# A change to a kernel

A Trainium2 kernel in raw Bass for eight cores. Each change is traced through the code before it is run; then its result is given, and at the end why.

## The inputs

From the reference program:

~~~python
D_MODEL = 2048
BATCH = 4
SEQ = 4096
DEPTH = 1
N_META = 16
ROPE_THETA = 10000.0
NORM_EPS = 1e-6
DA_HEADS = 4
DA_HEAD_DIM = 128
DA_V_DIM = 2 * DA_HEAD_DIM
DA_Q_WIDTH = DA_HEADS * 2 * DA_HEAD_DIM
DA_V_WIDTH = DA_HEADS * DA_V_DIM
Q_BLOCK = 128
RET_HEADS = 4
RET_QK_DIM = 256
RET_V_DIM = 256
RET_QK_WIDTH = RET_HEADS * RET_QK_DIM
RET_V_WIDTH = RET_HEADS * RET_V_DIM
CHUNK = 128
D_FF = 4 * D_MODEL
IN_WIDTH = 2 * DA_Q_WIDTH + DA_V_WIDTH + 2 * RET_QK_WIDTH + 2 * RET_V_WIDTH + 2 * D_MODEL
kernel_name = 'hybrid_diffattn_retention_gated_block'
def setup_inputs(seed: int = 0) -> dict:
    key = jax.random.key(seed)
    ks = jax.random.split(key, 16)
    f32 = jnp.float32
    def w(k, shape, fan_in):
        return jax.random.normal(k, shape, f32) * fan_in ** -0.5
    def gain(k, shape):
        return 1.0 + 0.02 * jax.random.normal(k, shape, f32)
    return {
        'x': jax.random.normal(ks[0], (BATCH, SEQ, D_MODEL), f32),
        'meta_tokens': jax.random.normal(ks[1], (N_META, D_MODEL), f32),
        'norm1_g': gain(ks[2], (DEPTH, D_MODEL)),
        'w_in': w(ks[3], (DEPTH, D_MODEL, IN_WIDTH), D_MODEL),
        'lam_q1': 0.1 * jax.random.normal(ks[4], (DEPTH, DA_HEAD_DIM), f32),
        'lam_k1': 0.1 * jax.random.normal(ks[5], (DEPTH, DA_HEAD_DIM), f32),
        'lam_q2': 0.1 * jax.random.normal(ks[6], (DEPTH, DA_HEAD_DIM), f32),
        'lam_k2': 0.1 * jax.random.normal(ks[7], (DEPTH, DA_HEAD_DIM), f32),
        'da_subln_g': gain(ks[8], (DEPTH, DA_V_DIM)),
        'w_pa': w(ks[9], (DEPTH, DA_V_WIDTH, D_MODEL), DA_V_WIDTH),
        'w_pr': w(ks[10], (DEPTH, RET_V_WIDTH, D_MODEL), RET_V_WIDTH),
        'w_o': w(ks[11], (DEPTH, D_MODEL, D_MODEL), D_MODEL),
        'norm2_g': gain(ks[12], (DEPTH, D_MODEL)),
        'w_up': w(ks[13], (DEPTH, D_MODEL, D_FF), D_MODEL),
        'w_down': w(ks[14], (DEPTH, D_FF, D_MODEL), D_FF),
        'normf_g': gain(ks[15], (D_MODEL,)),
    }
~~~

## The kernel

This version passes the check below. Parts that the changes do not touch are left out, as marked.

~~~python
import contextlib
import math
import numpy as np
import concourse.bass as bass
import concourse.mybir as mybir
from concourse.bass_utils import run_bass_kernel_spmd
F32 = mybir.dt.float32
BF16 = mybir.dt.bfloat16
AF = mybir.ActivationFunctionType
ALU = mybir.AluOpType
AXX = mybir.AxisListType.X
D = 2048
NOWN = 2048
# ... lines 14 to 16 left out
EPS = 1e-6
# ... lines 18 to 25 left out
C_NH = C_EP + 4
# ... lines 27 to 32 left out
SEQN = {key: n for n, key in enumerate(SEQ)}
# ... lines 34 to 36 left out
NST = 3
# ... lines 38 to 155 left out
def first_steps():
    eng, dur, need, rank, main = {}, {}, {}, {}, []
    size = {}
    def add(op, engine, length, after, prio=5, kb=0):
        eng[op], dur[op], need[op], rank[op] = engine, length, [a for a in after if a is not None], prio
        size[op] = kb
# ... lines 162 to 208 left out
        after = GATE_AFTER.get(b, ("gg", b - 3, 3, 1))
        add(("lg", b), "POOL", 1.2, [after], 1, 2048)
    last_rope = []
    def rope(br, p, hd, ti):
        n = 1.0 if ti != META else 0.35
        table = ("lr",) if ti == META else ("lt", SEQN[(br, hd, ti)])
        mm = ("d" if br == "da" else "r") + p
        for b in range(2):
            add(("rm", br, p, hd, ti, b), "DVE", 1.45 * n, [(mm, hd, ti, b), table] + last_rope[-1:], 3)
        after = [("rm", br, p, hd, ti, 0), ("rm", br, p, hd, ti, 1)]
# ... lines 219 to 274 left out
    def recurrence(hd, j):
        before = ("uu", hd, j - 1, 3) if j else ("uu", hd, META, 0)
        for cc in range(4):
# ... lines 278 to 289 left out
            rz = [("rz", (4 * hd + j - 1) // 4, (4 * hd + j - 1) % 4)] if 4 * hd + j > 0 else []
# ... lines 291 to 324 left out
    for b in range(NGB):
        for j in range(4):
            for q in range(2):
                n = 8 * b + 2 * j + q
                pe_main(("gg", b, j, q), 3.5, [("lg", b), ("lx", SEQN[("da", 3, 2 * j)])])
                prev = [("sh", (n - 2) // 8, (n - 2) // 2 % 4, (n - 2) % 2)] if n >= 2 else [("b4", 3, 3, 3), ("rz", 3, 3), ("kw",) + ROTS[-1], ("kw",) + ROTS[-2]]
                add(("sg", b, j, q), "ACT", 0.65, [("gg", b, j, q)] + prev, 4)
                prev = [("ss", (n - 4) // 8, (n - 4) // 2 % 4, (n - 4) % 2)] if n >= 4 else [("rz", 3, 3), ("kw",) + ROTS[-1], ("kw",) + ROTS[-2]]
                add(("sh", b, j, q), "DVE", 0.45, [("sg", b, j, q)] + prev, 4)
                add(("ss", b, j, q), "SP", 0.1, [("sh", b, j, q)], 1, 128)
    cum = [0.0]
    for op in main:
        cum.append(cum[-1] + dur[op])
    for hd in range(4):
        first = cum[mark[(hd, 2)]]
        if hd < 3:
            last = cum[mark[("da", hd + 1)]] - 14.0
        else:
            last = cum[mark[("ret", 4)]] + 230.0
        costs = [0.4 + width(i, g) / 512.0 for i, g in GROUPS]
        tot, acc, at = sum(costs), 0.0, 0
        for k, (i, g) in enumerate(GROUPS):
            goal = first + (last - first) * acc / tot
# ... lines 348 to 355 left out
            old = [("s3",) + divmod(bn - NST, 16), ("f4",) + divmod(bn - NST, 16)] if bn >= NST else []
            old += [("c2",) + divmod(bn - NST, 16) + (len(ATT[(bn - NST) % 16]) - 1,)] if bn >= NST else []
            for c in range(2):
                add(("qk", hd, i, g, c), "PE", 0.24 + (0.12 if g == 0 else 0.0), tiles + [main[at]], 6)
                add(("mn", hd, i, g, c), "DVE", 0.1 + 0.62 * w, [("qk", hd, i, g, c)] + old, 1)
                wr = [("tr", ohd) + GROUPS[ok]] if n >= NR else []
                add(("ex", hd, i, g, c), "ACT", 0.3 + 0.62 * w, [("mn", hd, i, g, c)] + wr + old, 1)
        av_n = 0
        for i in range(16):
# ... lines 365 to 369 left out
            for g in range(G):
# ... lines 371 to 376 left out
                add(("tr", hd, i, g), "PE", 0.26, [("c2", hd, i, g)], 1)
                add(("at", hd, i, g), "ACT", 0.15 + 0.5 * w, [("tr", hd, i, g)] + back(2, "av"), 1)
                wr = [("f4",) + divmod(bn - 2, 16)] if bn >= 2 and g == 0 else []
                add(("av", hd, i, g), "PE", 0.48, [("at", hd, i, g)] + [("vc", hd, t, 0 if t == META else 3) for t in kt_tiles(i, g)] + wr, 1)
            two = [("tt",) + divmod(bn - 2, 16)] if bn >= 2 else []
            add(("f1", hd, i), "ACT", 0.65, [("av", hd, i, g) for g in range(G)] + two, 1)
            add(("f3", hd, i), "POOL", 0.9, [("f1", hd, i)], 0)
            add(("f4", hd, i), "DVE", 0.55, [("f3", hd, i)], 1)
            add(("tt", hd, i), "PE", 0.13, [("f4", hd, i)], 2)
            o = 4 * hd + i // 4
# ... lines 387 to 394 stand in the diff
    if k in ("dk", "dq", "rk", "rq"):
        return [("rm", "da" if k[0] == "d" else "ret", k[1]) + op[1:]]
    if k == "rg":
        return [("th",) + op[1:], ("gm",) + op[1:]]
    if k == "qk":
# ... lines 400 to 402 left out
    return [({"nt": "nv", "dv": "vc", "rv": "vs", "rt": "tc", "ru": "uu", "tr": "at", "tt": "ot", "ra": "am", "rc": "rx",
              "gg": "sg"}[k],) + op[1:]]
def first_plan():
    eng, dur, need, rank, main, size = first_steps()
    left = {op: len(set(a)) for op, a in need.items()}
    users = {op: [] for op in need}
    for op, a in need.items():
        for b in set(a):
            users[b].append(op)
    seq = {op: n for n, op in enumerate(need)}
    end, free = {}, {e: 0.0 for e in ("PE", "ACT", "DVE", "POOL", "SP")}
# ... lines 414 to 417 left out
    bank, plan, dma = {}, [], 0.0
    def release(op, t):
        waiting[eng[op]].append((t, rank[op], seq[op], op))
# ... lines 421 to 432 left out
    while len(plan) < total:
        best = None
        for e in ("ACT", "DVE", "POOL", "SP"):
# ... lines 436 to 444 left out
        for x in waiting["PE"]:
            if x[3] not in mainpos or mainpos[x[3]] == nextmain:
                pc.append((max(free["PE"], x[0], 0.0 if x[3][0] == "av" else bt), x[1], x[2], x))
# ... lines 448 to 475 left out
class Waits:
# ... lines 477 to 480 left out
    def wait_ge(self, sem, value):
        if self.most.get(id(sem), 0) < value:
            self.most[id(sem)] = value
            self.flush()
            self.held = (sem, value)
# ... lines 486 to 489 left out
    def on(self, ins):
        if self.held is not None:
            ins._wait_ge(*self.held)
            self.held = None
        return ins
    def dma(self, out, in_):
        self.flush()
        return self.h.dma_start(out=out, in_=in_)
def build():
# ... lines 499 to 508 left out
    gb_d = dram("gb", [128, 3, D], F32, "ExternalInput")
# ... lines 510 to 514 left out
    w_o = dram("w_o", [8, 128, 4096], F32, "ExternalInput")
# ... lines 516 to 519 left out
    oaT_d = dram("oaT_d", [128, 8, NOWN], BF16, "Internal")
    orrT_d = dram("orrT_d", [128, 8, NOWN], BF16, "Internal")
    sig_d = dram("sig_d", [32, 4, 128, 512], BF16, "Internal")
    h1_d = dram("h1_d", [NOWN, D], F32, "Internal")
    h2_d = dram("h2_d", [NOWN, D], F32, "Internal")
    hnT_d = dram("hnT_d", [128, 16, NOWN], BF16, "Internal")
    plan, bank, _, _ = first_plan()
    with contextlib.ExitStack() as gs:
        def sem(name):
            return gs.enter_context(nc.semaphore(name))
# ... lines 530 to 532 left out
        top = {"o": base}
        def tile(name, shape, dt):
            n = int(np.prod(shape[1:])) * (4 if dt is F32 else 2)
            off = top["o"]
            top["o"] = off + (n + 31) // 32 * 32
            assert top["o"] <= nc.sbuf_usable_end, (name, top["o"])
            return nc.alloc_sbuf_tensor_at("sb_" + name, shape, dt, offset=off)
        def area(size, after=None):
# ... lines 541 to 552 left out
        negh = cst[:, C_NH:C_NH + 1]
        a_w0 = area(8192)
        a_w5 = area(8192)
        a_w1 = area(8192)
        a_kv = area(4096 + 16448 + 16896 + 8192 + 20480)
        a_lo = area(32768)
        a_hi = area(32768)
        a_xw = area(32768)
        a_att = area(10464)
        a_rm = area(1152)
        a_ret = area(5184)
        a_rq = area(4096)
# ... lines 565 to 660 left out
        s_gs = [sem("d_gsg%d" % i) for i in range(4)]
        s_mz = sem("d_mz")
        s_oat, s_ort, s_la, s_lo = sem("d_oat"), sem("d_ort"), sem("d_la"), sem("d_lo")
# ... lines 664 to 842 left out
        def act_first(h, w):
            w.wait_ge(s_cst, 16)
            for op in plan:
# ... lines 846 to 863 left out
                elif k == "vs":
# ... lines 865 to 872 left out
                    w.on(h.activation(out=rvb[rbuf(ti)][:, cc, :], in_=PS[bank[("rv", hd, ti, cc)]][:, 0:256], func=AF.Copy,
                                      scale=cst[:, zc:zc + 1])).then_inc(S["vs"], 1)
                elif k == "tc":
# ... lines 876 to 881 left out
                    dst, src = rkt[rbuf(ti)][:, :, :], pv.rearrange("p (c d) -> p c d", c=4)
                    if ti == META:
                        dst, src = rkt[rbuf(ti)][:, 0, :], pv[:, 0:256]
# ... lines 885 to 918 left out
                elif k == "ex":
# ... lines 920 to 926 left out
                    w.on(h.activation(out=pr[slot(hd, i, g)][:, c, 0:wd], in_=PS[bank[("qk", hd, i, g, c)]][:, 0:wd], func=AF.Exp,
                                      scale=-1.0, bias=mn[i % NST][:, c, g:g + 1],
# ... lines 929 to 937 left out
                elif k == "c1":
# ... lines 939 to 944 left out
                    w.on(h.activation(out=p1[gnum(hd, i, g) % 2][:, 0:wd], in_=pr[slot(hd, i, g)][:, 0, 0:wd], func=AF.Copy,
                                      scale=ab[i % NST][:, 0, g:g + 1])).then_inc(S["c1"], 1)
# ... lines 947 to 999 left out
        def dve_first(h, w):
            w.wait_ge(s_cst, 16)
            for op in plan:
# ... lines 1003 to 1026 left out
                elif k == "rm":
# ... lines 1028 to 1036 left out
                    else:
                        nq = SEQN[(br, hd, ti)]
                        w.wait_ge(s_rt[nq % 2], 16 * (nq // 2 + 1))
                        wd, cos, sin = 512, rt[nq % 2][:, 0, :], rt[nq % 2][:, 1, :]
                    mm = ("d" if br == "da" else "r") + p
# ... lines 1042 to 1044 left out
                    if br == "da" and p == "q":
                        w.on(h.scalar_tensor_tensor(out=by_cos[:, 0:wd], in0=ps, scalar=SC, in1=cos, op0=ALU.mult, op1=ALU.mult))
                        w.on(h.scalar_tensor_tensor(out=by_sin[:, 0:wd], in0=ps, scalar=SC, in1=sin, op0=ALU.mult,
                                                    op1=ALU.mult)).then_inc(S["rm"], 1)
                    else:
                        w.on(h.tensor_tensor(out=by_cos[:, 0:wd], in0=ps, in1=cos, op=ALU.mult))
                        w.on(h.tensor_tensor(out=by_sin[:, 0:wd], in0=ps, in1=sin, op=ALU.mult)).then_inc(S["rm"], 1)
                elif k == "vc":
                    _, hd, ti, cc = op
                    w.wait_ge(*done(("av", hd - 1) + last_g if hd else ("nt", 32, 1)))
# ... lines 1055 to 1057 left out
                elif k == "gm":
# ... lines 1059 to 1063 left out
                    w.on(h.scalar_tensor_tensor(out=sg[:, cc, :], in0=thb[:], scalar=1.0, in1=PS[bank[("rg", hd, ti, cc)]][:, 0:256],
                                                op0=ALU.add, op1=ALU.mult)).then_inc(S["gm"], 1)
                elif k == "am":
# ... lines 1067 to 1071 left out
                    w.on(h.tensor_tensor(out=smk[cc % 2][:], in0=PS[bank[("ra", hd, j, cc)]][:, 0:256], in1=rtab, op=ALU.mult)).then_inc(S["am"], 1)
# ... lines 1073 to 1086 left out
                elif k == "b4":
# ... lines 1088 to 1090 left out
                    w.on(h.scalar_tensor_tensor(out=onb[cc % 2][:], in0=PS[bank[("rb", hd, j, cc)]][:, 0:256], scalar=rst[cc % 2][:, 2:3],
                                                in1=sg[:, cc, :], op0=ALU.mult, op1=ALU.mult)).then_inc(S["b4"], 1)
# ... lines 1093 to 1098 left out
                elif k == "s1":
# ... lines 1100 to 1102 left out
                    w.on(h.tensor_reduce(out=sst[i % NST][:, 0:2], in_=mn[i % NST][:, :, 0:G], axis=AXX, op=ALU.min)).then_inc(S["s1"], 1)
                elif k == "s3":
# ... lines 1105 to 1118 left out
                    w.on(h.tensor_scalar(out=ab[q][:, 1, 0:G], in0=wg[q][:, 1, 0:G], scalar1=sst[q][:, 5:6], scalar2=neglam[:, 0:1],
                                         op0=ALU.mult, op1=ALU.mult)).then_inc(S["s3"], 1)
                elif k == "c2":
# ... lines 1122 to 1125 left out
                    w.on(h.scalar_tensor_tensor(out=P_[:, 0, 0:wd], in0=P_[:, 1, 0:wd], scalar=ab[i % NST][:, 1, g:g + 1],
                                                in1=p1[gnum(hd, i, g) % 2][:, 0:wd], op0=ALU.mult, op1=ALU.add)).then_inc(S["c2"], 1)
                elif k == "f4":
                    _, hd, i = op
                    w.wait_ge(*done(("f3", hd, i)))
                    w.on(h.scalar_tensor_tensor(out=oab[i % 2][:], in0=PS[KO + i % 2][:, 0:256], scalar=sst[i % NST][:, 0:1], in1=gs8,
                                                op0=ALU.mult, op1=ALU.mult)).then_inc(S["f4"], 1)
                elif k == "sh":
                    n = num[op] - 1
                    if n >= 4:
                        w.wait_ge(s_gs[n % 4], 16 * (n // 4))
# ... lines 1137 to 1143 left out
        def pool_first(h, w):
# ... lines 1145 to 1148 left out
            for op in plan:
                k = op[0]
                if k == "lw":
# ... lines 1152 to 1158 left out
                    src = w_da[hd, "kvq".index(pc)] if br == "da" else w_ret[hd, "kvqg".index(pc)]
                    w.dma(wsl[s][:, :, :].rearrange("p a c -> p (a c)"), src).then_inc(s_w[s], 16)
                elif k == "lg":
                    b = op[1]
                    w.wait_ge(*done(GATE_AFTER.get(b, ("gg", b - 3, 3, 1))))
                    w.dma(gw[b % 3][:, :, :].rearrange("p a c -> p (a c)"), w_gate[b]).then_inc(s_w[(5, 0, 1)[b % 3]], 16)
                elif k == "n3":
                    c = op[1]
                    w.wait_ge(*done(("n1", c)))
                    w.on(h.tensor_scalar(out=st4[c % NXB][:, 1:2], in0=st4[c % NXB][:, 0:1], scalar1=1.0 / D, scalar2=EPS,
                                         op0=ALU.mult, op1=ALU.add)).then_inc(S["n3"], 1)
                    w.wait_ge(S["n3"], 2 * num[op] - 1)
                    w.on(h.tensor_tensor(out=st4[c % NXB][:, 2:3], in0=st4[c % NXB][:, 1:2], in1=negh, op=ALU.pow)).then_inc(S["n3"], 1)
# ... lines 1172 to 1195 left out
                elif k == "b3":
# ... lines 1197 to 1199 left out
                    w.on(h.tensor_scalar(out=st[:, 1:2], in0=st[:, 0:1], scalar1=4.0 / 256, scalar2=cst[:, C_EP + hd:C_EP + hd + 1],
                                         op0=ALU.mult, op1=ALU.add)).then_inc(S["b3"], 1)
                    w.wait_ge(S["b3"], 2 * num[op] - 1)
                    w.on(h.tensor_tensor(out=st[:, 2:3], in0=st[:, 1:2], in1=negh, op=ALU.pow)).then_inc(S["b3"], 1)
                elif k == "f3":
# ... lines 1205 to 1210 left out
                    w.on(h.tensor_tensor(out=st[:, 0:1], in0=st[:, 7:8], in1=negh, op=ALU.pow)).then_inc(S["f3"], 1)
        def sp_first(h, w):
            w.dma(cst[:], cst_d[:, :]).then_inc(s_cst, 16)
            for op in plan:
                k = op[0]
                if k == "xl":
# ... lines 1217 to 1224 left out
                    if c == 0:
                        w.dma(g1[:], gb_d[:, 0, :]).then_inc(s_g1, 16)
# ... lines 1227 to 1260 left out
                elif k == "kw":
                    _, p, hd, ti = op
                    u = op[1:]
                    w.wait_ge(*done(("av", hd - 1) + last_g if hd else ("nt", 32, 1)))
# ... lines 1265 to 1270 left out
                elif k == "os":
                    _, hd, j = op
                    w.wait_ge(*done(("ot", hd, 4 * j + 3)))
                    w.dma(oaT_d[:, 2 * hd:2 * hd + 2, 512 * j:512 * j + 512], oat[:, :, :]).then_inc(s_oat, 16)
                elif k == "rz":
                    _, hd, j = op
                    w.wait_ge(*done(("rx", hd, j, 3)))
                    w.dma(orrT_d[:, 2 * hd:2 * hd + 2, 512 * j:512 * j + 512], ort[:, :, :]).then_inc(s_ort, 16)
                elif k == "ss":
                    _, blk, j, q = op
                    n = num[("sh", blk, j, q)] - 1
# ... lines 1282 to 1293 stand in the diff
        top["o"] = a_lo
        mlo = tile("mlo", [128, 8, NOWN], BF16)
        assert top["o"] <= a_hi
        top["o"] = a_hi
        mhi = tile("mhi", [128, 8, NOWN], BF16)
        top["o"] = a_w1
# ... lines 1300 to 1305 left out
        top["o"] = a_att
        p_m1 = [tile("pm1%d" % i, [128, 512], F32) for i in range(2)]
        p_m2 = [tile("pm2%d" % i, [128, 512], F32) for i in range(2)]
        s_pw = [sem("d_pw%d" % i) for i in range(2)]
        s_ps = [sem("d_ps%d" % i) for i in range(4)]
        s_ow = [sem("d_ow%d" % i) for i in range(4)]
        M = {k: sem("m_" + k) for k in ("pa", "pr", "m1", "m2", "mo")}
        UNITS = [(k, j, q) for k in range(8) for j in range(4) for q in range(2)]
# ... lines 1314 to 1321 stand in the diff
                    b = 2 * (u % 4) + r
                    if u >= 4:
                        w.wait_ge(M[m], u - 3)
                    else:
                        last = last_on[b]
                        for e in read_by(last) if last[0] != "av" else [("f4",) + last[1:3]]:
                            w.wait_ge(*done(e))
                    for kc in range(8):
                        ins = w.on(h.matmul(PS[b], p_w[k % 2][:, r, kc, q * 128:(q + 1) * 128], src[:, kc, j * 512:(j + 1) * 512],
                                            start=(kc == 0), stop=(kc == 7)))
                    ins.then_inc(M[name], 1)
        def dve_branch(h, w):
            w.wait_ge(*done(("tt", 3, 15)))
            w.wait_ge(s_oat, 16 * 16)
            for u in range(64):
# ... lines 1337 to 1341 left out
                w.on(h.tensor_tensor(out=p_m1[u % 2][:], in0=PS[b], in1=p_s[u % 4][:, 0, :], op=ALU.mult)).then_inc(M["m1"], 1)
                w.wait_ge(M["pr"], u + 1)
                w.on(h.tensor_tensor(out=p_m2[u % 2][:], in0=PS[b + 1], in1=p_s[u % 4][:, 1, :], op=ALU.mult)).then_inc(M["m2"], 1)
        def pool_branch(h, w):
            def weights(k):
                if k >= 2:
                    w.wait_ge(M["pr"], 8 * (k - 1))
                else:
                    w.wait_ge(*done(("gg", 14 + k, 3, 1)))
                w.dma(p_w[k % 2][:, 0, :, :].rearrange("p a c -> p (a c)"), w_pa[k]).then_inc(s_pw[k % 2], 16)
                w.dma(p_w[k % 2][:, 1, :, :].rearrange("p a c -> p (a c)"), w_pr[k]).then_inc(s_pw[k % 2], 16)
            weights(0)
            weights(1)
            for u, (k, j, q) in enumerate(UNITS):
                if j == 0 and q == 0 and 1 <= k < 7:
# ... lines 1357 to 1362 stand in the diff
                w.wait_ge(M["m1"], u + 1)
# ... lines 1364 to 1370 stand in the diff
            for u, (k, j, q) in enumerate(UNITS):
                if u >= 4:
                    w.wait_ge(M["m1"], u - 3)
                    w.wait_ge(M["m2"], u - 3)
                n = 64 + 8 * k + 2 * j + q
                w.wait_ge(s_gs[n % 4], 16 * (n // 4 + 1))
                for r in range(2):
# ... lines 1378 to 1384 stand in the diff
        o_h = [tile("oh%d" % i, [128, D], F32) for i in range(4)]
# ... lines 1386 to 1394 stand in the diff
        s_oT = [sem("d_oT%d" % i) for i in range(2)]
        O = {k: sem("o_" + k) for k in ("mm", "ad", "sq", "pw", "xn", "tr", "e0", "e1")}
        OU = [(c, nb) for nb in range(4) for c in range(4)] + [(c, nb) for c in range(4, 13) for nb in range(4)]
# ... lines 1398 to 1404 stand in the diff
                    w.wait_ge(O["e%d" % half], c)
                else:
                    w.wait_ge(M["m%d" % (half + 1)], 64)
                w.wait_ge(O["xn"], c + 1)
                pv = PS[6 + half].bitcast(BF16)
                for k in range(8):
                    kc = half * 8 + k
                    ins = w.on(h.transpose(pv[:, k * 128:(k + 1) * 128], o_n[c % 2][:, kc * 128:(kc + 1) * 128], ident))
                ins.then_inc(O["tr"], 1)
        def pe_out(h, w):
            for k, (c, nb) in enumerate(OU):
                b = k % 6
                if k >= 6:
                    w.wait_ge(O["ad"], k - 5)
                else:
                    w.wait_ge(M["m%d" % (b % 2 + 1)], 61 + b // 2)
                w.wait_ge(M["mo"], 56 + 2 * (c // 4) + 2)
                for half in range(2):
                    w.wait_ge(s_ow[nb], 32)
                    for kc in range(16):
# ... lines 1425 to 1432 stand in the diff
                w.wait_ge(O["tr"], 2 * (c - 2) + 2)
            else:
                w.wait_ge(M["mo"], 64)
            w.on(h.activation(out=o_n[c % 2][:], in_=o_h[c % 4][:], func=AF.Square, accum_out=o_s[c % 4][:, 0:1])).then_inc(O["sq"], 1)
        def act_evict(h, w, c):
            if c >= 2:
                w.wait_ge(s_oT[c % 2], 16 * (c // 2))
            w.wait_ge(O["tr"], 2 * c + 1)
            pv = PS[6].bitcast(BF16)
            w.on(h.activation(out=o_T[c % 2][:, 0:8, :], in_=pv.rearrange("p (k t) -> p k t", k=8), func=AF.Copy)).then_inc(O["e0"], 1)
# ... lines 1443 to 1447 left out
        def dve_norm(h, w, c):
            w.wait_ge(s_og, 16)
            w.wait_ge(O["pw"], 2 * c + 2)
            w.on(h.scalar_tensor_tensor(out=o_n[c % 2][:], in0=o_h[c % 4][:], scalar=o_s[c % 4][:, 2:3], in1=o_g[:], op0=ALU.mult,
                                        op1=ALU.mult)).then_inc(O["xn"], 1)
        def dve_evict(h, w, c):
            if c >= 2:
                w.wait_ge(s_oT[c % 2], 16 * (c // 2))
            elif c == 0:
                w.wait_ge(M["pa"], 64)
            w.wait_ge(O["tr"], 2 * c + 2)
            pv = PS[7].bitcast(BF16)
            w.on(h.tensor_copy(out=o_T[c % 2][:, 8:16, :], in_=pv.rearrange("p (k t) -> p k t", k=8))).then_inc(O["e1"], 1)
        def dve_out(h, w):
            for k, (c, nb) in enumerate(OU):
                w.wait_ge(s_oin[c % 4], 16 * (c // 4 + 1))
# ... lines 1464 to 1473 stand in the diff
            w.on(h.tensor_scalar(out=s[:, 1:2], in0=s[:, 0:1], scalar1=1.0 / D, scalar2=EPS, op0=ALU.mult, op1=ALU.add)).then_inc(O["pw"], 1)
            w.wait_ge(O["pw"], 2 * c + 1)
            w.on(h.tensor_tensor(out=s[:, 2:3], in0=s[:, 1:2], in1=negh, op=ALU.pow)).then_inc(O["pw"], 1)
        def pool_out(h, w):
            mlp_weights(w, 0)
            mlp_weights(w, 1)
            for c in range(16):
                pool_norm(h, w, c)
# ... lines 1482 to 1490 stand in the diff
                    w.wait_ge(s_oh[c % 4], 16 * (c // 4))
                w.dma(o_h[c % 4][:], xin[c * 128:(c + 1) * 128, :]).then_inc(s_oin[c % 4], 16)
            def put_norm(c):
                w.wait_ge(O["e0"], c + 1)
                w.wait_ge(O["e1"], c + 1)
                w.dma(hnT_d[:, :, c * 128:(c + 1) * 128], o_T[c % 2][:]).then_inc(s_oT[c % 2], 16)
# ... lines 1497 to 1526 stand in the diff
            top["o"] = a
# ... lines 1528 to 1549 stand in the diff
            L = up_banks[g]
            dn_banks.append([b for b in range(8) if b not in L] + L[2:] + L[:2])
            if g == 0:
                up_banks[1] = dn_banks[0][:6]
        def u_T(f):
            return (u_lo if f < 32 else u_hi)[:, f % 32, :]
        def mlp_weights(w, i):
            if i >= 3:
                g, b = divmod(i - 3, 64)
                if b < 32:
                    w.wait_ge(F["up"], 128 * g + 4 * (b + 1))
                else:
                    w.wait_ge(F["dn"], 8 * (32 * g + b - 31))
# ... lines 1563 to 1566 left out
            else:
                w.wait_ge(O["mm"], O_NB[2] + 1)
            b = i % 64
            w.dma(f_w[i % 3][:], w_up[b] if b < 32 else w_down[b - 32]).then_inc(s_fw[i % 3], 16)
        def mlp_inputs(w, g):
            for half in range(2):
                if g == 0:
                    w.wait_ge(O["mm"], O_NB[half] + 1)
                    for i in range(2):
                        w.wait_ge(s_oT[i], 16 * (2 * (half + 1)))
                else:
                    w.wait_ge(F["up"], 128)
                    for i in range(2):
                        w.wait_ge(s_oT[i], 16 * 8)
                t0 = 1024 * g + 512 * half
                w.dma(f_x[half][:, :, :], hnT_d[:, :, t0:t0 + 512]).then_inc(s_fx[half], 16)
        def pe_mlp(h, w):
            wi = 0
            for g in range(2):
                n = 0
                for blk in range(32):
# ... lines 1588 to 1590 left out
                    for half in range(2):
                        w.wait_ge(s_fx[half], 16 * (g + 1))
                        for q in range(2):
                            b = up_banks[g][n % 6]
                            if n >= 6:
                                w.wait_ge(F["rl"], 128 * g + n - 5)
                            elif g == 0:
                                w.wait_ge(O["ad"], 58 + n + 1)
                            else:
                                w.wait_ge(F["ad"], 24 + n + 1)
# ... lines 1601 to 1603 left out
                            ins.then_inc(F["up"], 1)
                            if g == 0 and 1 <= n <= 3:
                                pe_transposes(h, w, 12 + n)
                            n += 1
                for nb in range(4):
                    for fq in range(8):
# ... lines 1610 to 1612 left out
                        w.wait_ge(F["sq"], 128 * g + 16 * (fq + 1))
                        for m in range(8):
                            if fq == 0 and nb > 0:
                                w.wait_ge(F["ad"], 32 * g + 8 * (nb - 1) + m + 1)
                            elif fq == 0 and m >= 2:
                                w.wait_ge(F["rl"], 128 * g + 120 + m + 1)
                            elif fq == 0 and g == 0:
                                w.wait_ge(O["e%d" % m], 16)
                            elif fq == 0:
                                w.wait_ge(F["ad"], 32)
# ... lines 1623 to 1625 left out
                            ins.then_inc(F["dn"], 1)
        def act_mlp(h, w):
            for g in range(2):
                for n in range(128):
                    if g == 0 and 2 <= n <= 4:
                        act_evict(h, w, 11 + n)
                    if 128 * g + n >= 1:
                        w.wait_ge(F["sq"], 128 * g + n)
                    if g == 1 and n == 0:
                        w.wait_ge(F["ss"], 32)
                    w.wait_ge(F["up"], 128 * g + n + 1)
# ... lines 1637 to 1659 stand in the diff
                for n in range(128):
                    if g == 0 and n == 0:
                        dve_norm(h, w, 13)
                        dve_norm(h, w, 14)
                    if g == 0 and 2 <= n <= 4:
                        dve_evict(h, w, 11 + n)
                    if g == 0 and n == 64:
                        for i in range(2):
# ... lines 1668 to 1674 stand in the diff
                        w.wait_ge(F["dn"], 256)
                    w.wait_ge(F["rl"], 128 * g + n + 1)
                    half, q = n // 2 % 2, n % 2
                    w.on(h.tensor_tensor(out=u_T(n // 4 * 2 + q)[:, half * 512:half * 512 + 512], in0=f_r[:], in1=f_r[:],
                                         op=ALU.mult)).then_inc(F["sq"], 1)
                    if g == 0 and n == 0:
                        dve_norm(h, w, 15)
# ... lines 1682 to 1770 stand in the diff
                        w.wait_ge(F["ny"], m + 1)
# ... lines 1772 to 1791 stand in the diff
            pe_branch(h, w)
            pe_out(h, w)
            pe_mlp(h, w)
            w.flush()
# ... lines 1796 to 1829 left out
def _consts(half):
# ... lines 1831 to 1842 left out
    for h in range(4):
# ... lines 1844 to 1846 left out
        c[:, C_EP + h] = 4.0 * EPS * np.exp(-2.0 * lg[h] * (po + 1.0))
# ... lines 1848 to 1942 left out
~~~

## The check

Each version is built for the chip and then run in the instruction-level simulator with its race detector on. The run must end, and the outputs must be finite and agree with the reference within bounds. A version can fail by a data race, a semaphore race, a deadlock, NaN or inf, wrong values, a read of memory that it has not written, or a refusal by the build. The simulator fills memory that was never written with NaN and refuses most reads of bytes that still belong to an earlier tile.

## Change 1, to the kernel above

~~~diff
--- before.py
+++ after.py
@@ -387,8 +387,8 @@
             add(("ot", hd, i), "ACT", 0.4, [("tt", hd, i)] + ([("os",) + divmod(o - 1, 4)] if o else []), 3)
             if i % 4 == 3:
                 add(("os", hd, i // 4), "SP", 0.1, [("ot", hd, q) for q in range(i - 3, i + 1)], 1, 256)
-    add(("la",), "SP", 0.1, [("os", 3, j) for j in range(4)] + [("tt", 3, 15)], 1, 4096)
-    add(("lo",), "SP", 0.1, [("rz", 3, 3), ("os", 3, 3), ("tt", 3, 15)], 1, 4096)
+    for q in range(8):
+        add(("la", q), "SP", 0.1, [("rz", 3, 3), ("os", 3, 3), ("tt", 3, 15), ("gg", 11 + q // 2, 2 * (q % 2), 0)], 1, 1024)
     return eng, dur, need, rank, main, size
 def read_by(op):
     k = op[0]
@@ -1282,12 +1282,13 @@
                     w.wait_ge(*done(("sh", blk, j, q)))
                     w.dma(sig_d[2 * blk + q, j], gsg[n % 4][:]).then_inc(s_gs[n % 4], 16)
                 elif k == "la":
-                    w.wait_ge(s_oat, 16 * 16)
-                    w.dma(p_a[:], oaT_d[:, :, :]).then_inc(s_la, 16)
-                elif k == "lo":
+                    q = 2 * (op[1] % 4)
                     w.wait_ge(s_ort, 16 * 16)
                     w.wait_ge(s_oat, 16 * 16)
-                    w.dma(p_r[:], orrT_d[:, :, :]).then_inc(s_lo, 16)
+                    if op[1] < 4:
+                        w.dma(p_a[:, q:q + 2, :], oaT_d[:, q:q + 2, :]).then_inc(s_la, 16)
+                    else:
+                        w.dma(p_r[:, q:q + 2, :], orrT_d[:, q:q + 2, :]).then_inc(s_lo, 16)
         top["o"] = a_kv
         p_a = tile("pa", [128, 8, NOWN], BF16)
         p_r = tile("pr_", [128, 8, NOWN], BF16)
@@ -1314,8 +1315,8 @@
         def m_T(fb):
             return (mlo if fb < 8 else mhi)[:, fb % 8, :]
         def pe_branch(h, w):
-            w.wait_ge(s_la, 16)
-            w.wait_ge(s_lo, 16)
+            w.wait_ge(s_la, 16 * 4)
+            w.wait_ge(s_lo, 16 * 4)
             for u, (k, j, q) in enumerate(UNITS):
                 w.wait_ge(s_pw[k % 2], 32 * (k // 2 + 1))
                 for r, (name, src, m) in enumerate((("pa", p_a, "m1"), ("pr", p_r, "m2"))):
@@ -1357,6 +1358,10 @@
                     weights(k + 1)
                 if j == 3 and q == 0 and k < 4:
                     w.dma(o_w[k][:, :, :].rearrange("p a c -> p (a c)"), w_o[k]).then_inc(s_ow[k // 2], 16)
+                if u == 40:
+                    for i in range(4):
+                        w.wait_ge(s_gs[i], 16 * 32)
+                    w.dma(o_w[5][:, :, :].rearrange("p a c -> p (a c)"), w_o[5]).then_inc(s_ow[2], 16)
                 if u == 56:
                     w.wait_ge(M["pr"], 56)
                     w.dma(o_w[4][:, :, :].rearrange("p a c -> p (a c)"), w_o[4]).then_inc(s_ow[2], 16)
@@ -1364,7 +1369,7 @@
                 w.wait_ge(M["m2"], u + 1)
                 w.on(h.tensor_tensor(out=m_T(2 * k + q)[:, j * 512:(j + 1) * 512], in0=p_m1[u % 2][:], in1=p_m2[u % 2][:],
                                      op=ALU.add)).then_inc(M["mo"], 1)
-            for b in range(5, 8):
+            for b in range(6, 8):
                 w.dma(o_w[b][:, :, :].rearrange("p a c -> p (a c)"), w_o[b]).then_inc(s_ow[b // 2], 16)
         def sp_branch(h, w):
             w.wait_ge(*done(("gg", 13, 3, 1)))
@@ -1378,7 +1383,7 @@
                     w.dma(p_s[u % 4][:, r, :], sig_d[2 * k + q + 16 * r, j]).then_inc(s_ps[u % 4], 16)
         o_w = []
         for b in range(8):
-            top["o"] = (a_xw, a_xw + 8192, a_xw + 16384, a_xw + 24576, a_w1, a_kv, a_kv + 8192, a_kv + 16384)[b]
+            top["o"] = (a_xw, a_xw + 8192, a_xw + 16384, a_xw + 24576, a_w1, a_ret, a_kv + 8192, a_kv + 16384)[b]
             o_w.append(tile("ow%d" % b, [128, 16, 256], BF16))
         top["o"] = a_kv + 24576
         o_T = [tile("oT%d" % i, [128, 16, 128], BF16) for i in range(2)]
@@ -1386,9 +1391,8 @@
         top["o"] = a_att
         o_n = [tile("on%d" % i, [128, D], BF16) for i in range(2)]
         o_s = [tile("os%d" % i, [128, 4], F32) for i in range(4)]
-        top["o"] = a_ret
+        top["o"] = a_kv
         o_g = tile("og", [128, D], F32)
-        assert top["o"] <= a_rq + 4096
         s_og = sem("d_og")
         s_oin = [sem("d_oin%d" % i) for i in range(4)]
         s_oh = [sem("d_oh%d" % i) for i in range(4)]
@@ -1398,7 +1402,8 @@
         OU += [(c, nb) for nb in (2, 0, 1, 3) for c in range(13, 16)]
         O_LAST = {c: max(k for k, u in enumerate(OU) if u[0] == c) for c in range(16)}
         O_NB = {nb: max(k for k, u in enumerate(OU) if u[1] == nb) for nb in range(4)}
-        O_END = {k: c for c, k in O_LAST.items()}
+        O_NORM = {(13, 14, 18, 19)[c] if c < 4 else O_LAST[c] + 1: c for c in range(13)}
+        O_TR = {16 + 2 * c if c < 5 else O_LAST[c] + 3: c for c in range(13)}
         def pe_transposes(h, w, c):
             for half in range(2):
                 if c >= 1:
@@ -1425,8 +1430,8 @@
                         ins = w.on(h.matmul(PS[b][:, half * 256:(half + 1) * 256], m_T(kc)[:, c * 128:(c + 1) * 128],
                                             o_w[2 * nb + half][:, kc, :], start=(kc == 0), stop=(kc == 15)))
                 ins.then_inc(O["mm"], 1)
-                if k - 3 in O_END and O_END[k - 3] < 13:
-                    pe_transposes(h, w, O_END[k - 3])
+                if k in O_TR:
+                    pe_transposes(h, w, O_TR[k])
         def act_square(h, w, c):
             w.wait_ge(O["ad"], O_LAST[c] + 1)
             if c >= 2:
@@ -1464,10 +1469,10 @@
                 w.wait_ge(O["mm"], k + 1)
                 nsl = slice(nb * 512, (nb + 1) * 512)
                 w.on(h.tensor_tensor(out=o_h[c % 4][:, nsl], in0=PS[k % 6], in1=o_h[c % 4][:, nsl], op=ALU.add)).then_inc(O["ad"], 1)
-                if k - 4 in O_END and O_END[k - 4] < 13:
-                    dve_evict(h, w, O_END[k - 4])
-                if k - 1 in O_END and O_END[k - 1] < 13:
-                    dve_norm(h, w, O_END[k - 1])
+                if k - 1 in O_TR:
+                    dve_evict(h, w, O_TR[k - 1])
+                if k in O_NORM:
+                    dve_norm(h, w, O_NORM[k])
         def pool_norm(h, w, c):
             s = o_s[c % 4]
             w.wait_ge(O["sq"], c + 1)
@@ -1482,9 +1487,6 @@
                 if c == 12:
                     mlp_weights(w, 2)
         def sp_out(h, w):
-            for i in range(4):
-                w.wait_ge(s_gs[i], 16 * 32)
-            w.dma(o_g[:], gb_d[:, 1, :]).then_inc(s_og, 16)
             def rows(c):
                 if c >= 4:
                     w.wait_ge(O["xn"], c - 3)
@@ -1497,30 +1499,30 @@
             w.wait_ge(M["pr"], 64)
             for c in range(4):
                 rows(c)
+            w.dma(o_g[:], gb_d[:, 1, :]).then_inc(s_og, 16)
             for c in range(16):
+                if c == 13:
+                    mlp_inputs(w, 0)
                 w.wait_ge(O["ad"], O_LAST[c] + 1)
                 w.dma(h1_d[c * 128:(c + 1) * 128, :], o_h[c % 4][:]).then_inc(s_oh[c % 4], 16)
                 if 4 <= c + 3 < 16 and c >= 1:
                     rows(c + 3)
                 if 1 <= c <= 13:
                     put_norm(c - 1)
-                if c == 13:
-                    mlp_inputs(w, 0)
             for c in range(13, 16):
                 put_norm(c)
         top["o"] = a_xw
         f_x = [tile("fx%d" % i, [128, 16, 512], BF16) for i in range(2)]
-        top["o"] = a_xw
-        f_row1 = [tile("fr%d" % i, [128, D], F32) for i in range(4)]
-        top["o"] = a_att
-        f_row1.append(tile("fr4", [128, D], F32))
         top["o"] = a_lo
         u_lo = tile("ulo", [128, 32, 1024], BF16)
         assert top["o"] <= a_xw
+        top["o"] = a_lo
+        f_row1 = [tile("fr%d" % i, [128, D], F32) for i in range(8)]
         top["o"] = a_kv
         u_hi = tile("uhi", [128, 32, 1024], BF16)
         assert top["o"] <= a_lo
-        top["o"] = a_kv + 49152
+        top["o"] = a_kv + 40960
+        f_g0 = tile("fg0", [128, D], F32)
         f_row0 = [tile("fq%d" % i, [128, D], F32) for i in range(2)]
         f_w = []
         for a in (a_w5, a_w0, a_w1):
@@ -1528,22 +1530,22 @@
             f_w.append(tile("fw%d" % len(f_w), [128, 4096], BF16))
         top["o"] = a_att
         f_p = [tile("fp%d" % i, [128, 512], F32) for i in range(4)]
+        top["o"] = a_ret
+        f_p += [tile("fp%d" % i, [128, 512], F32) for i in range(4, 8)]
+        top["o"] = a_ret
+        f_g1 = tile("fg1", [128, D], F32)
         top["o"] = a_att + 8192 + 64 * 4
         f_r = tile("frl", [128, 512], F32)
         f_s = tile("fs", [128, 2, 8, 8], F32)
         assert top["o"] <= a_ret
-        top["o"] = a_ret
-        f_g = tile("fg", [128, D], F32)
         s_fw = [sem("d_fw%d" % i) for i in range(3)]
         s_fx = [sem("d_fx%d" % i) for i in range(2)]
-        s_fp = [sem("d_fp%d" % i) for i in range(4)]
-        s_fo = [sem("d_fo%d" % i) for i in range(4)]
+        s_fp = [sem("d_fp%d" % i) for i in range(8)]
+        s_fo = [sem("d_fo%d" % i) for i in range(8)]
         s_fg = sem("d_fg")
         s_r0 = [sem("d_fr0%d" % i) for i in range(2)]
         s_y0 = [sem("d_fy0%d" % i) for i in range(2)]
-        s_r1 = [sem("d_fr1%d" % i) for i in range(5)]
-        s_y1 = [sem("d_fy1%d" % i) for i in range(5)]
-        F = {k: sem("f_" + k) for k in ("up", "rl", "sq", "dn", "ad", "ss", "nt", "np", "ny")}
+        F = {k: sem("f_" + k) for k in ("up", "rl", "sq", "dn", "ad", "ss", "nt", "np", "ny", "pm", "na", "nq")}
         up_banks = [[4, 5, 0, 1, 2, 3], None]
         dn_banks = []
         for g in range(2):
@@ -1637,23 +1639,29 @@
                     w.on(h.activation(out=f_r[:], in_=PS[up_banks[g][n % 6]], func=AF.Relu)).then_inc(F["rl"], 1)
                 for nb in range(4):
                     for m in range(8):
-                        src = f_row1[m % 5][:, 1536:2048] if g == 1 and nb == 3 else f_p[(8 * nb + m) % 4][:]
+                        last = g == 1 and nb == 3
+                        src = f_row1[m][:, 1536:2048] if last else f_p[m][:]
                         w.wait_ge(F["sq"], 128 * (g + 1))
                         k = 32 * g + 8 * nb + m
                         if k:
                             w.wait_ge(F["ss"], k)
                         w.wait_ge(F["ad"], k + 1)
                         w.on(h.activation(out=f_r[:], in_=src, func=AF.Square, accum_out=f_s[:, g, m, nb:nb + 1])).then_inc(F["ss"], 1)
-        def dve_stats(h, w, g, m):
-            w.wait_ge(F["ss"], 32 * g + 24 + m + 1)
-            w.on(h.tensor_reduce(out=f_s[:, g, m, 4:5], in_=f_s[:, g, m, 0:4], axis=AXX, op=ALU.add)).then_inc(F["nt"], 1)
+                        if last and m >= 1:
+                            act_scale(h, w, m - 1)
+            act_scale(h, w, 7)
+        def act_scale(h, w, m):
+            w.wait_ge(F["pm"], m + 1)
+            w.wait_ge(F["np"], 2 * (8 + m) + 2)
+            w.on(h.activation(out=f_row1[m][:, 0:1024], in_=f_row1[m][:, 0:1024], func=AF.Copy,
+                              scale=f_s[:, 1, m, 6:7])).then_inc(F["na"], 1)
         def dve_rows(h, w, g, m):
-            row = f_row0[m % 2] if g == 0 else f_row1[m % 5]
+            row, gf, lo = (f_row0[m % 2], f_g0, 0) if g == 0 else (f_row1[m], f_g1, 1536)
             if g == 0:
                 w.wait_ge(s_r0[m % 2], 16 * (m // 2 + 1))
-            w.wait_ge(s_fg, 16)
+                w.wait_ge(s_fg, 16)
             w.wait_ge(F["np"], 2 * (8 * g + m) + 2)
-            w.on(h.scalar_tensor_tensor(out=row[:], in0=row[:], scalar=f_s[:, g, m, 6:7], in1=f_g[:], op0=ALU.mult,
+            w.on(h.scalar_tensor_tensor(out=row[:, lo:], in0=row[:, lo:], scalar=f_s[:, g, m, 6:7], in1=gf[:, lo:], op0=ALU.mult,
                                         op1=ALU.mult)).then_inc(F["ny"], 1)
         def dve_mlp(h, w):
             for g in range(2):
@@ -1668,7 +1676,7 @@
                             w.wait_ge(s_oT[i], 16 * 8)
                         for i in range(4):
                             w.wait_ge(s_oh[i], 16 * 4)
-                    if g == 1 and n == 112:
+                    if g == 1 and n == 80:
                         for i in range(2):
                             w.wait_ge(s_y0[i], 16 * 4)
                     if n == 0 and g == 1:
@@ -1682,89 +1690,90 @@
                     if g == 1 and n % 8 == 7 and n < 64:
                         dve_rows(h, w, 0, n // 8)
                 for nb in range(4):
+                    last = g == 1 and nb == 3
+                    if last:
+                        w.wait_ge(F["ss"], 56)
+                        w.on(h.tensor_reduce(out=f_s[:, 1, :, 4], in_=f_s[:, 1, :, 0:3], axis=AXX, op=ALU.add)).then_inc(F["nt"], 1)
+                        w.wait_ge(F["nt"], 9)
+                        w.on(h.tensor_scalar(out=f_s[:, 1, :, 4], in0=f_s[:, 1, :, 4], scalar1=D * EPS, scalar2=None,
+                                             op0=ALU.add)).then_inc(F["nt"], 1)
+                        w.wait_ge(s_fg, 32)
+                        for m in range(8):
+                            w.wait_ge(s_fp[m], 16 * 9)
+                            w.on(h.tensor_tensor(out=f_row1[m][:, 0:1536], in0=f_row1[m][:, 0:1536], in1=f_g1[:, 0:1536],
+                                                 op=ALU.mult)).then_inc(F["pm"], 1)
                     for m in range(8):
-                        k = 8 * nb + m
-                        if g == 1 and nb == 3:
-                            buf = f_row1[m % 5][:, 1536:2048]
-                            w.wait_ge(s_r1[m % 5], 32 * (m // 5 + 1))
-                        else:
-                            buf = f_p[k % 4][:]
-                            w.wait_ge(s_fp[k % 4], 16 * ((32 * g + k) // 4 + 1))
+                        buf = f_row1[m][:, 1536:2048] if last else f_p[m][:]
+                        w.wait_ge(s_fp[m], 16 * (9 if last else 4 * g + nb + 1))
                         w.wait_ge(F["dn"], 8 * (32 * g + 8 * nb + 7) + m + 1)
                         w.on(h.tensor_tensor(out=buf, in0=PS[dn_banks[g][m]], in1=buf, op=ALU.add)).then_inc(F["ad"], 1)
-                        if nb == 3 and m >= 1:
-                            dve_stats(h, w, g, m - 1)
-                            if g == 1 and m >= 3:
-                                dve_rows(h, w, 1, m - 3)
-                dve_stats(h, w, g, 7)
-                if g == 1:
-                    for m in range(5, 8):
-                        dve_rows(h, w, 1, m)
+                        if last and m >= 1:
+                            dve_rows(h, w, 1, m - 1)
+                if g == 0:
+                    w.wait_ge(F["ss"], 32)
+                    for m in range(8):
+                        w.on(h.tensor_reduce(out=f_s[:, g, m, 4:5], in_=f_s[:, g, m, 0:4], axis=AXX, op=ALU.add)).then_inc(F["nt"], 1)
+                else:
+                    dve_rows(h, w, 1, 7)
         def pool_mlp(h, w):
             for i in range(3, 128):
                 if i == 67:
                     for m in range(8):
-                        pool_root(h, w, 0, m)
+                        s = f_s[:, 0, m, :]
+                        w.wait_ge(F["nt"], m + 1)
+                        w.on(h.tensor_scalar(out=s[:, 5:6], in0=s[:, 4:5], scalar1=1.0 / D, scalar2=EPS, op0=ALU.mult,
+                                             op1=ALU.add)).then_inc(F["np"], 1)
+                        w.wait_ge(F["np"], 2 * m + 1)
+                        w.on(h.tensor_tensor(out=s[:, 6:7], in0=s[:, 5:6], in1=negh, op=ALU.pow)).then_inc(F["np"], 1)
                 mlp_weights(w, i)
+            w.wait_ge(F["nt"], 10)
             for m in range(8):
-                pool_root(h, w, 1, m)
-        def pool_root(h, w, g, m):
-            n = 8 * g + m
-            w.wait_ge(F["nt"], n + 1)
-            w.on(h.tensor_scalar(out=f_s[:, g, m, 5:6], in0=f_s[:, g, m, 4:5], scalar1=1.0 / D, scalar2=EPS, op0=ALU.mult,
-                                 op1=ALU.add)).then_inc(F["np"], 1)
-            w.wait_ge(F["np"], 2 * n + 1)
-            w.on(h.tensor_tensor(out=f_s[:, g, m, 6:7], in0=f_s[:, g, m, 5:6], in1=negh, op=ALU.pow)).then_inc(F["np"], 1)
+                s = f_s[:, 1, m, :]
+                w.wait_ge(F["ss"], 56 + m + 1)
+                w.on(h.tensor_scalar(out=s[:, 5:6], in0=s[:, 3:4], scalar1=s[:, 4:5], scalar2=1.0 / D, op0=ALU.add,
+                                     op1=ALU.mult)).then_inc(F["np"], 1)
+                w.wait_ge(F["np"], 2 * (8 + m) + 1)
+                w.on(h.tensor_tensor(out=s[:, 6:7], in0=s[:, 5:6], in1=negh, op=ALU.pow)).then_inc(F["np"], 1)
+                w.wait_ge(F["pm"], m + 1)
+                w.wait_ge(F["np"], 2 * (8 + m) + 2)
+                w.on(h.tensor_scalar(out=f_row1[m][:, 1024:1536], in0=f_row1[m][:, 1024:1536], scalar1=s[:, 6:7], scalar2=None,
+                                     op0=ALU.mult)).then_inc(F["nq"], 1)
         def sp_mlp(h, w):
-            w.wait_ge(O["xn"], 16)
-            w.dma(f_g[:], gb_d[:, 2, :]).then_inc(s_fg, 16)
-            w.wait_ge(O["tr"], 32)
+            for i in range(2):
+                w.wait_ge(s_oT[i], 16 * 8)
+            w.wait_ge(O["mm"], 64)
             for i in range(4):
                 w.wait_ge(s_oh[i], 16 * 4)
-            def load_piece(g, k):
-                nb, m = divmod(k, 8)
-                n = 32 * g + k
-                if n >= 4:
-                    w.wait_ge(s_fo[k % 4], 16 * (n // 4))
-                r = (8 * g + m) * 128
-                w.dma(f_p[k % 4][:], h1_d[r:r + 128, nb * 512:nb * 512 + 512]).then_inc(s_fp[k % 4], 16)
-            def store_piece(g, k):
-                nb, m = divmod(k, 8)
-                n = 32 * g + k
-                w.wait_ge(F["ad"], n + 1)
-                w.wait_ge(F["ss"], n + 1)
-                r = (8 * g + m) * 128
-                w.dma(h2_d[r:r + 128, nb * 512:nb * 512 + 512], f_p[k % 4][:]).then_inc(s_fo[k % 4], 16)
+            def load_pieces(g, nb):
+                n = 4 * g + nb
+                for m in range(8):
+                    if n:
+                        w.wait_ge(s_fo[m], 16 * n)
+                    r = (8 * g + m) * 128
+                    w.dma(f_p[m][:], h1_d[r:r + 128, nb * 512:nb * 512 + 512]).then_inc(s_fp[m], 16)
+            def store_pieces(g, nb):
+                n = 4 * g + nb
+                for m in range(8):
+                    w.wait_ge(F["ad"], 8 * n + m + 1)
+                    w.wait_ge(F["ss"], 8 * n + m + 1)
+                    r = (8 * g + m) * 128
+                    w.dma(h2_d[r:r + 128, nb * 512:nb * 512 + 512], f_p[m][:]).then_inc(s_fo[m], 16)
             def row0(m):
                 if m >= 2:
                     w.wait_ge(s_y0[m % 2], 16 * (m // 2))
-                else:
+                w.dma(f_row0[m % 2][:], h2_d[m * 128:m * 128 + 128, :]).then_inc(s_r0[m % 2], 16)
+            load_pieces(0, 0)
+            mlp_inputs(w, 1)
+            for g in range(2):
+                for nb in range(4 if g == 0 else 3):
+                    store_pieces(g, nb)
+                    if 4 * g + nb < 6:
+                        load_pieces((4 * g + nb + 1) // 4, (nb + 1) % 4)
+                if g == 0:
                     w.wait_ge(F["dn"], 256)
-                w.dma(f_row0[m % 2][:], h2_d[m * 128:m * 128 + 128, :]).then_inc(s_r0[m % 2], 16)
-            def row1(m):
-                if m >= 5:
-                    w.wait_ge(s_y1[m % 5], 16)
-                elif m == 4:
-                    for i in range(4):
-                        w.wait_ge(s_fo[i], 16 * 14)
-                else:
-                    w.wait_ge(F["up"], 256)
-                r = (8 + m) * 128
-                w.dma(f_row1[m % 5][:, 0:1536], h2_d[r:r + 128, 0:1536]).then_inc(s_r1[m % 5], 16)
-                w.dma(f_row1[m % 5][:, 1536:2048], h1_d[r:r + 128, 1536:2048]).then_inc(s_r1[m % 5], 16)
-            for g in range(2):
-                npc = 32 if g == 0 else 24
-                for k in range(4):
-                    load_piece(g, k)
-                for k in range(npc):
-                    if g == 0 and k == 0:
-                        mlp_inputs(w, 1)
-                    store_piece(g, k)
-                    if k >= 1 and k + 3 < npc:
-                        load_piece(g, k + 3)
-                for i in range(4):
-                    w.wait_ge(s_fo[i], 16 * (8 if g == 0 else 14))
-                if g == 0:
+                    w.dma(f_g0[:], gb_d[:, 2, :]).then_inc(s_fg, 16)
+                    for m in range(8):
+                        w.wait_ge(s_fo[m], 16 * 4)
                     row0(0)
                     row0(1)
                     for m in range(8):
@@ -1772,20 +1781,24 @@
                         w.dma(y[m * 128:m * 128 + 128, :], f_row0[m % 2][:]).then_inc(s_y0[m % 2], 16)
                         if m + 2 < 8:
                             row0(m + 2)
-            for m in range(5):
-                row1(m)
             for m in range(8):
+                w.wait_ge(s_fo[m], 16 * 7)
+            w.dma(f_g1[:], gb_d[:, 2, :]).then_inc(s_fg, 16)
+            w.wait_ge(F["dn"], 8 * (32 + 24 + 4))
+            for m in range(8):
+                r = (8 + m) * 128
+                w.dma(f_row1[m][:, 0:1536], h2_d[r:r + 128, 0:1536]).then_inc(s_fp[m], 16)
+                w.dma(f_row1[m][:, 1536:2048], h1_d[r:r + 128, 1536:2048]).then_inc(s_fp[m], 16)
+            for m in range(8):
+                w.wait_ge(F["na"], m + 1)
+                w.wait_ge(F["nq"], m + 1)
                 w.wait_ge(F["ny"], 8 + m + 1)
                 r = (8 + m) * 128
-                w.dma(y[r:r + 128, :], f_row1[m % 5][:]).then_inc(s_y1[m % 5], 16)
-                if m + 5 < 8:
-                    row1(m + 5)
-            for i in range(5):
-                w.wait_ge(s_y1[i], 32 if i < 3 else 16)
+                w.dma(y[r:r + 128, :], f_row1[m][:]).then_inc(s_fo[m], 16)
+            for m in range(8):
+                w.wait_ge(s_fo[m], 16 * 8)
             for i in range(2):
                 w.wait_ge(s_y0[i], 16 * 4)
-            for i in range(4):
-                w.wait_ge(s_fo[i], 16 * 14)
         def pe_program(h):
             w = Waits(h)
             pe_first(h, w)
~~~

### Trace

1. Hunks in order.
 - Plan: ops `("la",)`/`("lo",)` become eight `("la", q)`.
 - `sp_first`: quarter loads of `p_a`/`p_r` on `s_la`/`s_lo`; `pe_branch` waits 64 on each.
 - `pool_branch`: `o_w[5]` loads at u == 40, now at `a_ret`; `o_g` moves to `a_kv`.
 - `O_END` becomes `O_NORM`/`O_TR`, used in `pe_out` and `dve_out`.
 - `sp_out`: `o_g` load after `rows(0..3)`; `mlp_inputs(w, 0)` at the top of c == 13.
 - Tiles: eight `f_row1` over `u_lo`, eight `f_p`, `f_g0` in `u_hi`, `f_g1` at `a_ret`; new semaphores pm, na, nq; `s_r1`/`s_y1` go.
 - ACT, DVE, Pool and SP tails are rewritten.

2. Quarter loads. q = 0..7 names gg blocks 11, 11, 12, 12, 13, 13, 14, 14 with j 0 or 2, all below 16 (128 stores over 8 per block). Each op waits `s_ort` 256 and `s_oat` 256, which the old second load also did. `op[1] < 4` gives slices 0:2, 2:4, 4:6, 6:8 of `p_a`; 4..7 do the same for `p_r`. Four increments of 16 make 64, as `w.wait_ge(s_la, 16 * 4)` asks. All os stores precede in SP order through `("os", 3, 3)` in the needs and the `ot` chain. No cycle.

3. `o_w[5]` at `a_ret`. It takes 8192 bytes; the removed assert held for the same 8192 bytes at the same place. Who still uses them at u == 40? Pool waits `s_gs[i]` at 16 * 32, and 128 `ss` stores over four semaphores are 32 each. Could `p_s` lie there? Its addresses are left out, but the old code loaded `o_g` there after only the `s_gs` waits while the last `p_s` units could still be read, and that version passes, so it does not. `s_ow[2]` still collects two loads before `w.wait_ge(s_ow[nb], 32)`.

4. `o_g` at `a_kv` overlays the start of `p_a`, which the `pa` matmuls read. SP waits only `M["pr"]` 64. Does this cover `pa`? The `pr` matmuls of unit 63 follow its `pa` matmuls, and the Trainium skill's TensorE page states that matmuls start and complete in program order. `o_w[6]` begins at `a_kv + 8192`, where `o_g` ends. Covered.

5. `OU` positions: `O_LAST` is 12..15 for c 0..3, then 19, 23, ... 51 for c 4..12, then 61, 62, 63. `O_NORM` has keys 13, 14, 18, 19, 20, 24, ... 52. `O_TR` has 16, 18, 20, 22, 24, 26, 30, ... 54. Keys are distinct in each.

6. Is there a cycle among PE, DVE and ACT?
 - Norm 0 follows add 13, norm 1 follows add 14. PE transposes 0 after unit 16, needing xn 1: present.
 - Evict 0 follows add 17 (mm 18, PE unit 17, issued after transposes 0). Transposes 1 after unit 18 need xn 2 and e0, e1 at 1: present.
 - Norm 2 at add 18 needs square 2, which needs tr 2: present. At add 19, DVE does evict 1 first, then norm 3, whose square needs tr 4 (transposes 1).
 - Norm 4 at add 20 needs ad 20 and tr 6 (transposes 2, after unit 20, needing xn 3 and e 2): met by add 20's own mm 21 and what follows it on PE.
 - Middle, c = 8: last unit 35, norm at 36, transposes at 38, evict after add 39. Last, c = 12: 51, 52, 54, 55.
 The ACT order of `act_out` is left out; the alternating order that serves the old code, square c before evict c-1, also serves here.

7. SP beside this. `put_norm(0)` at c = 1 waits evict 0 (add 17), which needs row 4, issued just before it. `put_norm(1)` waits evict 1 (add 19), row 4 again. `put_norm(2)` waits evict 2 (add 21), row 5, issued at c = 2. `put_norm(4)` at c = 5 waits evict 4 (add 25), row 6, issued at c = 3. No cycle.

8. `mlp_inputs(w, 0)` at the head of c = 13: it waits mm 58 and 61 and `s_oT` 32 and 64. Puts 0..11 have been issued, and row 15 was issued at c = 12. PE reaches unit 60 through ad 55; evict 12 after add 55 needs put 10, issued at c = 11. It closes.

9. Tile overlays in the MLP. `f_p[4..7]` at `a_ret` cover `o_w[5]`: `w.wait_ge(O["mm"], 64)` precedes. `f_p[0..3]` cover `o_n`: `s_oT` at 128 follows e0/e1 16, hence tr 32. `f_g0` at byte 40960 of `u_hi` is f = 32 + 20 = 52, written in g 1 from n = 104; DVE waits `s_y0` at n == 80, after the rows ended at n = 63. Loading `f_g0` and `f_row0` waits dn 256. At the end `f_row0` reaches 65536 bytes, inside `u_hi`. The DVE write of `u_hi` at n = 64 in g 0 covers `o_g`; its last reader, norm 15, fed transposes whose puts are in the `s_oT` 128 wait.

10. `f_row1`: 8 × 8192 = 65536 bytes, exactly `u_lo`. The load waits `8 * (32 + 24 + 4)` = 480 = 256 + 192 + 32: g 1, nb 3, fq 0..3 done. The sq wait `16 * (fq + 1)` matches f up to 8(fq + 1), so fq 0..3 is f < 32; the matmul index lines themselves are left out. PE order makes every earlier read complete. h2 columns 0:1536 were stored: `s_fo[m]` at 112 = 7 stores.

11. Piece counts. Loads have n = 0..6, stores n = 0..6. DVE waits `4 * g + nb + 1`, from 1 to 7, then 9 after two row loads. After `store_pieces(0, 3)` comes `load_pieces(1, 0)`; after n = 5 `load_pieces(1, 2)`; n = 6 loads nothing. `f_g1` overwrites `f_p[4..7]` only after seven stores each, which waited ad and ss. `s_fg` goes 16, 32.

12. Stats. g 0 gives nt 1..8, then the reduce 9 and the add 10. The [128,8,3] to [128,8] reduction matches the form of `s1`. Pool forms (s3 + s4)/D, and s4 holds the three sums plus D*EPS, so the mean plus EPS. `np` reaches 2(8 + m) + 2 for each m. The operands are SBUF only on Pool, and pointer plus immediate scalars appear in passing code.

13. Scaling. DVE multiplies 0:1536 by gain (pm); ACT scales 0:1024, Pool 1024:1536, DVE 1536:2048 by root and gain. Each column gets both factors once. ACT and Pool wait pm and np; DVE rows wait np, hence ss, hence the ACT square of those columns. The y store waits na, nq and ny 8 + m + 1.

14. Is the tail a cycle? DVE waits ss 56, then `s_fg` 32 (SP after ad/ss 56), then `s_fp` 144 (dn 480). PE at nb 3 needs ad at most 56, already given, and Pool weights wait only dn. Then add m, rows m-1 needs np of m-1, which needs square m-1; ACT does scale m-2 between, needing np of m-2. For m = 7 the last rows and `act_scale(h, w, 7)` follow both loops. It drains; `s_fo` ends at 8 × 16.

15. No fault found. The riskiest access is the `f_row1` load over `u_lo` while PE still runs nb 3; the dn 480 wait closes it. Residual doubt lies in left-out lines, such as the order of `act_out`. The forecast is a pass.

Verdict before the run: it passes the check (chance of passing: 84 in 100).

### Result

The version passed the check. It also gave the right result on a Trainium2 chip.

## Why change 1 passed

A near version deadlocked:

~~~text
DeadlockException: Deadlock detected!
simulate(): machine quiescent with 19 timeline(s) still parked — deadlock:
  core 0 I-19197: parked on SemWait { wait: SyncWait { sync_type: semaphore, id: 211, ant_name: Some("o_e0"), wait_mode: sem_ge_imm, wait_value: Some(4), wait_reg: None }, receive_overhead_ns: 12 }
  core 0 I-31740: parked on SemWait { wait: SyncWait { sync_type: semaphore, id: 210, ant_name: Some("o_tr"), wait_mode: sem_ge_imm, wait_value: Some(7), wait_reg: None }, receive_overhead_ns: 8 }
[cut]
~~~

From that version to this one:

~~~diff
--- before.py
+++ after.py
@@ -1403,6 +1403,6 @@
         O_LAST = {c: max(k for k, u in enumerate(OU) if u[0] == c) for c in range(16)}
         O_NB = {nb: max(k for k, u in enumerate(OU) if u[1] == nb) for nb in range(4)}
-        O_NORM = {(13, 14, 18, 20)[c] if c < 4 else O_LAST[c] + 1: c for c in range(13)}
-        O_TR = {16 + 2 * c if c < 4 else O_LAST[c] + 3: c for c in range(13)}
+        O_NORM = {(13, 14, 18, 19)[c] if c < 4 else O_LAST[c] + 1: c for c in range(13)}
+        O_TR = {16 + 2 * c if c < 5 else O_LAST[c] + 3: c for c in range(13)}
         def pe_transposes(h, w, c):
             for half in range(2):
~~~

Two dictionaries are inverted: `O_NORM` and `O_TR` map a unit position to a chunk, so two chunks on one key silently leave only the later one. `O_LAST` is 12 to 15 for chunks 0 to 3, then 19, 23, up to 51. With `(13, 14, 18, 19)[c]`, chunk 3 takes 19 and chunk 4 takes 20. With `16 + 2 * c if c < 5`, chunks 3 and 4 take 22 and 24, and chunk 5 takes 26. All keys differ, so all 13 norms and transposes are issued.

The near version put norm 3 at 20, which is also `O_LAST[4] + 1`, and transposes 3 at 22, which is also `O_LAST[4] + 3`. Chunk 4 overwrote chunk 3 in both. Transposes 0, 1 and 2 bring `o_tr` to 6, and `act_evict` of chunk 3 waits `2 * c + 1` = 7: the parked wait in the message. `o_e0` stays at 3. The wait for 4 is likely `pe_transposes` of chunk 4, though `put_norm(3)` on SP waits for the same value; the message names no engine. The rule is Python's: a repeated key in a dict comprehension keeps the last value.

The trace in hindsight. The forecast was right. Step 5 decided it: it lists the keys and finds them "distinct in each", which is exactly what the near version broke; steps 6 and 7 then follow the norms, transposes, evicts and puts of sample chunks and find no cycle. Step 3 inferred the place of `p_s` without its printed address, step 6 assumed the order in `act_out`, and step 10 the matmul's use of `f`; step 14's word on Pool weights also passes over left-out lines in `mlp_weights`. The simulator pass settles these as far as its run goes, and the right result on the chip agrees.

To carry over. When a schedule is kept as a dict from position to chunk and hand-set positions meet a formula, list every key and check that none repeats: a repeat drops a chunk's instructions, and waits that count them may never come true.
